# A change to a kernel

A Trainium2 kernel in raw Bass. Each change is traced through the code before it is run; then its result is given, and at the end why.

## The inputs

From the reference program:

~~~python
D_MODEL = 1024
BATCH = 1
SEQ = 128
DEPTH = 2
DEC_BATCH = 1
DEC_SEQ = 512
PAST_LEN = 128
GRID_W = 64
N_MOD = 9
D_FF = 2816
H_MLA = 8
QK_NOPE = 64
ROPE_DIM = 32
V_HD = 64
Q_LORA = 256
KV_LORA = 128
D_MLA = H_MLA * V_HD
MLA_SCALE = (QK_NOPE + ROPE_DIM) ** -0.5
H_RWKV = 4
RWKV_HD = 64
D_RWKV = H_RWKV * RWKV_HD
LORA_WA = 64
LORA_G = 128
RWKV_COLS = 3 * D_RWKV + 4 * LORA_WA + LORA_G
DECAY_SCALE = 0.6065306597126334
RWKV_GN_EPS = 64e-5
H_RET = 4
RET_DK = 64
RET_DV = 64
D_RET = H_RET * RET_DV
RET_CHUNK = 128
RET_COLS = 2 * H_RET * RET_DK + 3 * D_RET
RET_GN_EPS = 1e-5
D_MIX = D_MLA + D_RWKV + D_RET
IN_COLS = Q_LORA + KV_LORA + ROPE_DIM + RWKV_COLS + RET_COLS
ROPE_BASE = 10000.0
Q_BLOCK = 128
NORM_EPS = 1e-6
kernel_name = 'hybrid_mla_rwkv7_retention_prefix_dit_step'
_drawn_inputs = setup_inputs
def setup_inputs(seed: int = 0) -> dict:
    key = jax.random.key(seed)
    keys = jax.random.split(key, 40)
    counter = [0]
    def nk():
        kk = keys[counter[0]]
        counter[0] += 1
        return kk
    def nrm(shape, s=1.0):
        return s * jax.random.normal(nk(), shape, jnp.float32)
    def gain(shape):
        return 1.0 + nrm(shape, 0.05)
    rwkv_off = jnp.array([0.0, 0.0, 0.0, 0.0, 0.85, 1.0, 0.0, 1.0], jnp.float32)[None, :, None]
    rwkv_sc = jnp.array([0.5, 0.5, 0.5, 0.5, 0.05, 0.05, 0.1, 0.05], jnp.float32)[None, :, None]
    return {
        'x_prompt': nrm((BATCH, SEQ, D_MODEL)),
        'x_sample': nrm((DEC_BATCH, DEC_SEQ, D_MODEL)),
        'cache_mla_ckv': nrm((DEC_BATCH, DEPTH, PAST_LEN, KV_LORA)),
        'cache_mla_krope': nrm((DEC_BATCH, DEPTH, PAST_LEN, ROPE_DIM)),
        'state_rwkv': nrm((DEC_BATCH, DEPTH, 2, H_RWKV, RWKV_HD, RWKV_HD), 0.5),
        'state_ret': nrm((DEC_BATCH, DEPTH, 2, H_RET, RET_DK, RET_DV), 0.5),
        'c': nrm((DEC_BATCH, D_MODEL)),
        'c_ctx': nrm((D_MODEL,)),
        'norm_g': gain((DEPTH, 6, D_MODEL)),
        'w_mod': nrm((DEPTH, D_MODEL, N_MOD * D_MODEL), D_MODEL ** -0.5),
        'b_mod': nrm((DEPTH, N_MOD * D_MODEL), 0.02),
        'ffn_wi': nrm((DEPTH, 2, D_MODEL, 2 * D_FF), D_MODEL ** -0.5),
        'ffn_wo': nrm((DEPTH, 2, D_FF, D_MODEL), D_FF ** -0.5),
        'w_in': nrm((DEPTH, D_MODEL, IN_COLS), D_MODEL ** -0.5),
        'w_out': nrm((DEPTH, D_MIX, D_MODEL), D_MIX ** -0.5),
        'mla_norm_q': gain((DEPTH, Q_LORA)),
        'mla_norm_kv': gain((DEPTH, KV_LORA)),
        'mla_wq_up': nrm((DEPTH, Q_LORA, H_MLA * (QK_NOPE + ROPE_DIM)), Q_LORA ** -0.5),
        'mla_wkv_up': nrm((DEPTH, KV_LORA, H_MLA * (QK_NOPE + V_HD)), KV_LORA ** -0.5),
        'rwkv_mu': jax.random.uniform(nk(), (DEPTH, RWKV_COLS), jnp.float32),
        'rwkv_vec': rwkv_off + rwkv_sc * nrm((DEPTH, 8, D_RWKV)),
        'rwkv_lora_up': nrm((DEPTH, 4, LORA_WA, D_RWKV), 0.5 * LORA_WA ** -0.5),
        'rwkv_g_up': nrm((DEPTH, LORA_G, D_RWKV), LORA_G ** -0.5),
        'ret_gn': gain((DEPTH, 2, D_RET)),
    }
def setup_inputs(seed=0):
    import zlib
    import numpy as np
    out = dict(_drawn_inputs(seed))
    spreads = {}
    factors = {'cache_mla_ckv': 2.959, 'cache_mla_krope': 5.228, 'state_rwkv': 12.058, 'mla_norm_q': 8.0}
    for name, (base, spread) in spreads.items():
        noise = np.random.default_rng([zlib.crc32(name.encode()), seed]).standard_normal(out[name].shape)
        drawn = base * np.exp(spread * noise) if base else spread * noise
        out[name] = __import__('jax').numpy.asarray(drawn.astype(out[name].dtype))
    for name, factor in factors.items():
        out[name] = (out[name] * factor).astype(out[name].dtype)
    return out
~~~

## The kernel

This version passes the check below. Parts that the changes do not touch are left out, as marked.

~~~python
from contextlib import ExitStack
import numpy as np
import concourse.bass as bass
from concourse import mybir
F32 = mybir.dt.float32
F32R = mybir.dt.float32r
ALU = mybir.AluOpType
ACT = mybir.ActivationFunctionType
AX = mybir.AxisListType.X
P = 128
D = 1024
KD = D // P
DEPTH = 2
LAT, CTX, PAST = 512, 128, 128
TOK = LAT + CTX
NT = TOK // P
NL = LAT // P
D_FF = 2816
NF = D_FF // P
H_MLA, NOPE, ROPE, VHD = 8, 64, 32, 64
# ... lines 21 to 30 left out
SUBS = ("ffn", "mix", "ffn")
# ... lines 32 to 52 left out
LOW_SLOT = {"ffn": (10, 11, 13), "mix": (7, 8, 8)}
CUT_SLOT = {"ffn": (12, 14), "mix": (6, 7)}
GATE_SLOT = {"ffn": (5, 6, 7, 8), "mix": (4, 4, 5, 5)}
# ... lines 56 to 61 stand in the diff
def rw_col(t):
    return 1 + P * t if t < NL else 2 + LAT
C_GQ, C_GKV, C_MU, C_V4, C_V5, C_V6, C_AB, C_N = 0, 2, 3, 12, 14, 16, 18, 22
KK_BANK = (1, 3)
STATE_BANK = (7, 5, 7)
def flip(c):
    return 4 * (c % 2)
def wa_bank(c, d):
    return 6 + d if c == 0 else (5 + 2 * d) ^ flip(c - 1)
def side_bank(c, b):
# ... lines 72 to 83 left out
        self.at, self.end = start, start + size
# ... lines 85 to 89 left out
def build(nc, i, o):
    ctx = ExitStack()
    with ctx:
        base = (nc.sbuf_base + 127) // 128 * 128
        whole = Fixed(base, nc.sbuf_usable_end - base)
        def place(name, shape, at, dt=F32):
# ... lines 96 to 133 left out
        part_hi = [place(f"part_hi{s}", [P, HK, P], r_hi + at, F32R) for s, at in enumerate(part_at)]
        part_lo = [place(f"part_lo{s}", [P, HK, P], r_lo + at, F32R) for s, at in enumerate(part_at)]
# ... lines 136 to 141 left out
        sum3_lo = [place(f"sum3_lo{k}", [P, 2, HT], at, F32R)
                   for k, at in enumerate((at_gates + s_words, r_wor + 4 * s_words))]
        sums = [place(f"sums{b}", [P, HK, HT], r_act + 4 * 5 * D + b * s_words) for b in range(2)]
        f_p1, f_p5, f_u2, f_s2 = (place(name, [P, HT], at_sg + 4 * HT * n)
                                  for n, name in enumerate(("f_p1", "f_p5", "f_u2", "f_s2")))
# ... lines 147 to 167 left out
        PS = ctx.enter_context(nc.psum_tensor("PS", [P, 8, 512], F32))
# ... lines 169 to 309 left out
        sml = keep("sml", [P, 40])
# ... lines 311 to 332 left out
        Pm = keep("Pm", [P, 2, TOK], rb)
# ... lines 334 to 338 left out
        mx = keep("mx", [P, 40], rb)
        nb = keep("nb", [P, 40], rb)
        rsum = keep("rsum", [P, 40], rb)
# ... lines 342 to 390 left out
        kk = keep("kk", [P, 2, RWW], rb)
# ... lines 392 to 403 left out
        X = [keep(f"X{d}", [P, NH, P], rq) for d in range(2)]
# ... lines 405 to 432 left out
        GN = ((yc, sqg, gst), (yc2, sqg2, gst2))
        S = {}
        def stage(name, per):
            S[name] = Stage(ctx.enter_context(nc.semaphore(name)), per)
        def series(name, per, *names):
            s_ = ctx.enter_context(nc.semaphore(name))
            for turn, one in enumerate(names):
                S[one] = Stage(s_, per, turn, len(names))
        stage("mix_columns", 16)
        stage("mla_tables", 16 * 6)
        stage("mla_weights", 16)
        stage("ret_tables", 16 * 10)
        stage("lora_tables", 16 * 6)
        stage("rwkv_tables", 16 * 2)
        stage("finish_tables", 16 * 2)
        stage("rwkv_states", 16 * 2)
        stage("mix_stored", 16 * 4)
        for name, per in (("rs_q", 3), ("kr", 3), ("kr_all", 1), ("kr_rest", 3), ("q_mm", 8), ("q_top", 8),
                          ("q_rope", 24), ("k_mm", 4), ("k_even", 4), ("k_odd", 4), ("v_mm", 6),
                          ("v_out", 6), ("s_mm", 40), ("p_exp", 40), ("pv", 40)):
            stage(name, per)
        series("probs_turned", 40, "p_T5", "p_T")
        series("probs_turned_out", 40, "pt5", "pt")
        series("squares_gained", 1, "sq_qkv", "q_gained")
        series("mean_squares", 1, "ms_q", "ms_kv")
        series("kv_latent", 1, "rc_kv", "ckv")
        series("kv_sums", 1, "ss_qkv", "rt_kv")
        series("cached_kv", 1, "co_T", "co")
        series("row_maxima", 40, "s_max", "s_bias")
        series("attended", 5, "r_inv", "o_out")
        for name, per in (("rot_mm", 4), ("rot_sin", 4), ("rot_cos", 4), ("roped", 4), ("kt_T", 5), ("kt_out", 5),
                          ("v_decayed", 5), ("kv_mm", 5), ("kv_out", 5), ("ret_chain", 12), ("rs_mm", 5), ("rs_masked", 5),
                          ("q_decayed", 4), ("ro_mm", 5), ("ret_in", 2)):
            stage(name, per)
        for name, per in (("gn_sq", 10), ("gn_scaled", 10), ("g_silu", 1), ("g_gain", 5)):
            stage(name, per)
        series("gated", 5, "g_mul", "ret_o")
        series("gn_statistics", 10, "gn_sum", "gn_mean", "gn_centred")
        stage("gn_ss", 10)
        series("gn_rstd", 10, "gn_ms", "gn_rs")
        for name, per in (("mix_constants", 5), ("nbr_sum", 9), ("own_part", 9), ("shifted", 9), ("kk_inv", 4), ("lora_act", 2)):
            stage(name, per)
        series("chunk_tensor", 5, "wa_mm", "cs_mm", "tok_T")
        series("chunk_scalar", 5, "w_tanh", "a_tanh", "decays", "p_inv", "alpha_tok", "kappa_tok")
        series("chunk_vector", 5, "w_bias", "w_sig", "a_sig", "pc", "alpha", "rho", "b_a", "beta", "rk", "beta_tok", "v_tok",
               "bv")
        series("chunk_gpsimd", 5, "kd_a", "kd", "kd_sum", "kappa")
        series("solve_products", 5, "lb_mm0", "lb_mm1", "lk_mm0", "lk_mm1", "lv_mm0", "lv_mm1")
        series("masked_products", 5, "lm40", "lm41")
        series("chunk_rows_out", 5, "lb0", "lb1", "lko0", "lko1")
# ... lines 483 to 489 stand in the diff
        stage("t10", 30)
        stage("t11", 30)
        series("solve_results", 5, "gh_mm0", "gh_mm1", "fin_mm0", "fin_mm1", "yl_mm0", "yl_mm1")
        series("gh_out", 5, "gh0", "gh1")
        series("yl", 5, "yl_out0", "yl_out1")
        series("n", 5, "n_out0", "n_out1")
        series("mt_rg", 4, "mt_out0", "rg_out0", "mt_out1", "rg_out1")
        for d in range(2):
            for name, per in (("x", 50), ("xt", 10), ("dx_mm", 25)):
                stage(name + str(d), per)
        for name, per in (("gate_mm", 5), ("gate_out", 5), ("cols_T", 6), ("cols_out", 6)):
            stage(name, per)
        series("states", 3, "st_mm", "st_out")
        series("latent_y", 4, "y_mm", "y_sum")
        series("all_columns", 2, "all_T", "all_out")
        series("rwkv_finish", 5, "y_dirs", "y_gain", "y_bonus", "rwkv_o")
        def until(eng, l, name, k):
            if S[name].per * l + k > 0:
                eng.wait_ge(S[name].sem, S[name].value(l, k))
        def PP(bank, at, n):
            return PSF[:, bank * 512 + at:bank * 512 + at + n]
        def mix_tables(sp, l):
# ... lines 512 to 514 left out
            for dst, src in ((cosm[:], i["cosm"]), (sinm[:], i["sinm"]), (wk[:], i["wk"][l]), (wv[:], i["wv"][l]),
                             (ckvT[:, 0:PAST], i["ckvc"][l]), (krT[0:ROPE, 0:PAST], i["krc"][l])):
                sp.dma_start(dst, src).then_inc(S["mla_tables"].sem, 16)
        def mix_sync(sp, l):
# ... lines 519 to 522 left out
            for dst, src in ((permT[:], i["permT"]), (dmask[:], i["dmask"]), (xi[:], i["xi"]), (zeta[:], i["zeta"]),
                             (gch[:], i["gch"]), (rgn[:], i["rgn"][l]),
                             (Rall[:, 0, 0, :, :], i["st_ret"][l][:, 0]), (Rall[:, NL - 1, 1, :, :], i["st_ret"][l][:, 1])):
                sp.dma_start(dst, src).then_inc(S["ret_tables"].sem, 16)
            until(sp, l, "q_rope", 24)
            until(sp, l, "co", 1)
            for dst, src in ((cosr[:], i["cosr"]), (sinr[:], i["sinr"])):
                sp.dma_start(dst, src).then_inc(S["ret_tables"].sem, 16)
# ... lines 531 to 536 left out
            for dst, src in ((v01[:], i["v01"][l]), (upw[:], i["upw"][l]), (upa[:], i["upa"][l]), (hsel[:], i["hsel"]),
                             (tri[:], i["tri"]), (lvl[:], i["lvl"])):
                sp.dma_start(dst, src).then_inc(S["lora_tables"].sem, 16)
            until(sp, l, "ret_o", 5)
            for dst, src in ((id64[:], i["id64"]), (mask2[:], i["mask2"])):
                sp.dma_start(dst, src).then_inc(S["rwkv_tables"].sem, 16)
            until(sp, l, "o_out", 5)
            until(sp, l, "mix_stored", 48)
            for dst, src in ((STa[:, 0, 0, :, :], i["st_rwkv"][l][:, 0]),
                             (STa[:, NL - 1, 1, :, :], i["st_rwkv"][l][:, 1])):
                sp.dma_start(dst, src).then_inc(S["rwkv_states"].sem, 16)
            until(sp, l, "wa_mm", 5)
            until(sp, l, "w_bias", 5)
            for dst, src in ((gup[:], i["gup"][l]), (v7[:], i["v7"][l])):
                sp.dma_start(dst, src).then_inc(S["finish_tables"].sem, 16)
# ... lines 552 to 555 left out
        def split(bank, rows=P):
            return ((0, 384, PSF[0:rows, bank * 512 + P:bank * 512 + 512]),
                    (384, TOK, PSF[0:rows, bank * 512 + 512:bank * 512 + 768]))
        def mix_squares(pe, l):
            until(pe, l, "sq_qkv", 1)
            pe.wait_ge(s_me, MOD_FIRST + 1 + MOD_STAGES.index(3 * l + 1))
# ... lines 562 to 568 left out
        def mix_tensor(pe, l):
            n = 3 * l + 1
            def keys(hp, b):
                for c in range(2):
                    mm = pe.matmul(PP(b, P, 384) if c == 0 else PP(b + 1, 0, 384), wk[:, hp * P:(hp + 1) * P],
# ... lines 574 to 605 left out
            vals(4, 2)
            until(pe, l, "v_out", 2)
            vals(5, 3)
# ... lines 609 to 615 stand in the diff
                else:
                    until(pe, l, "v_out", 6)
                    query_out(1)
# ... lines 619 to 627 left out
                    for a, z, dst in split(b):
                        mm = pe.matmul(dst, q, KT[0:96, h, a:z], start=True, stop=True)
                else:
# ... lines 631 to 637 stand in the diff
                    pe.transpose(PP(2 * (x_ % 2), 0, P), Pm[:, x_ % 2, 4 * P:5 * P], ident[:]).then_inc(S["p_T5"].sem, 1)
                for kt in range(4 if t < NL else 1):
# ... lines 640 to 649 stand in the diff
                        at = slice(half * 64, (half + 1) * 64)
                        mm = pe.matmul(PS[at, 5, h * VHD:(h + 1) * VHD],
                                       PT[:, x_ % 2, kt * P + half * 64:kt * P + (half + 1) * 64],
                                       V[:, kt if t < NL else 5, h * VHD:(h + 1) * VHD], start=(kt == 0),
                                       stop=(kt == nk - 1))
                mm.then_inc(S["pv"].sem, 1)
# ... lines 656 to 673 left out
            def kv(t):
# ... lines 675 to 678 left out
                for h in range(NH):
                    ft, pr = divmod(h, 2)
# ... lines 681 to 684 left out
            def ret_scores(t):
# ... lines 686 to 689 left out
                for h in range(NH):
                    ft, pr = divmod(h, 2)
                    r = slice(pr * HD, (pr + 1) * HD)
# ... lines 693 to 695 left out
            def ret_out(t):
# ... lines 697 to 700 left out
                def dst(d, h):
                    ft, pr = divmod(h, 2)
                    return PS[:, 6 + pr, (2 * d + ft) * HD:(2 * d + ft + 1) * HD]
                for d in range(2):
                    for h in range(NH):
                        for at in (slice(0, 64), slice(64, P)):
                            mm = pe.matmul(dst(d, h)[at], Sm[:, h, d, at], retv[:, t, h * HD:(h + 1) * HD],
                                           start=(d == 0 and h < 2), stop=(t == NL and d == 1 and h >= 2))
                if t < NL:
                    for d in range(2):
                        for h in range(NH):
                            ft, pr = divmod(h, 2)
                            r = slice(pr * HD, (pr + 1) * HD)
# ... lines 714 to 716 left out
            def beside(x_):
# ... lines 718 to 720 left out
                if x_ == 5:
                    query_out(7)
                    pe.transpose(PS[:, 6, 0:P], ckvT[:, PAST + LAT:PAST + TOK], ident[:])
                    pe.transpose(PS[:, 6, P:P + ROPE], mz[0:ROPE, 3, LAT:TOK], ident[0:ROPE, 0:ROPE])\
# ... lines 725 to 731 left out
                if 0 <= x_ - OUT_STEP < 2 * NT:
                    t, part = divmod(x_ - OUT_STEP, 2)
                    if part == 0:
                        ret_scores(t)
                    else:
                        ret_out(t)
                if x_ == 30:
# ... lines 739 to 748 stand in the diff
            scores(1)
            for x_ in range(40):
                if x_ < 5:
                    if x_ in (1, 3):
# ... lines 753 to 764 left out
        def first_half_out(a_, l, q):
            n, j = 3 * l + 1, q % 2
            a_.wait_ge(s_in, u0(n) + q + 1)
            src = PP(3 * j, P, TOK)
            if q < 2 or q in (6, 7):
                dst = {0: mz[:, 0, :], 1: mz[:, 2, :], 6: rqk[:, 0, :], 7: rqk[:, 2, :]}[q]
                a_.activation(dst, src, ACT.Copy).then_inc(s_ea, 1)
            elif q < 8:
                f = {2: RW_R, 3: RW_K, 4: RW_V, 5: RW_ZW}[q]
                a_.activation(rwz[:, f, 1:1 + LAT], src[:, 0:LAT], ACT.Copy)
                a_.activation(rwz[:, f, 2 + LAT:2 + TOK], src[:, LAT:TOK], ACT.Copy).then_inc(s_ea, 1)
            elif q == 8:
                a_.activation(rwz[:, RW_ZG, 1:1 + 384], src[:, 0:384], ACT.Copy).then_inc(s_ea, 1)
# ... lines 778 to 783 left out
        def mix_scalar_ahead(a_, l, q):
# ... lines 785 to 790 left out
            if q == 7:
                until(a_, l, "sq_qkv", 1)
                for k in range(2):
                    m = a_.activation(mz[:, k, :], mz[:, k, :], ACT.Copy, scale=mcol[:, C_GQ + k:C_GQ + k + 1])
# ... lines 795 to 802 left out
        def mix_scalar(a_, l, first_cuts):
# ... lines 804 to 820 left out
            top(1, 0)
            vals(4)
# ... lines 823 to 837 stand in the diff
                    until(a_, l, "p_T5", x_ + 1)
                    a_.activation(PT[:, x_ % 2, 512:TOK], PP(2 * (x_ % 2), 0, P), ACT.Copy).then_inc(S["pt5"].sem, 1)
# ... lines 840 to 842 left out
            def beside(x_):
# ... lines 844 to 855 left out
                t, part = divmod(x_ - OUT_STEP - 2, 2)
                if part == 0 and 0 <= t < NT:
# ... lines 858 to 861 left out
                    lora_tanh(a_, l, RW_ZG)
                if x_ == 29:
                    key_squares(a_, l)
                if x_ == 32:
                    prep_scalar(a_, l, 0, 0)
                if x_ in (35, 36):
                    prep_scalar(a_, l, 0, x_ - 34)
            until(a_, l, "rs_q", 3)
            probs(0)
            for x_ in range(40):
                if x_ < 5:
                    top(x_ + 3, 6)
# ... lines 874 to 891 left out
        def gn_square(a_, l, x_):
# ... lines 893 to 895 left out
            yc_, sqg_, _ = GN[x_ // NT]
            a_.activation(sqg_[:, x_ % 2, :], yc_[:, x_ % 2, :], ACT.Square).then_inc(S["gn_sq"].sem, 1)
        def second_half_out(v_, l, q):
# ... lines 899 to 908 left out
            elif q < 8:
                f = {2: RW_R + 1, 3: RW_K + 1, 4: RW_V + 1, 5: RW_ZA}[q]
                v_.tensor_copy(rwz[:, f, 1:1 + GA[1]], hi_)
                v_.tensor_copy(rwz[:, f, 1 + GA[1]:1 + LAT], lo_[:, 0:P])
                v_.tensor_copy(rwz[:, f, 2 + LAT:2 + TOK], lo_[:, P:2 * P]).then_inc(s_eb, 1)
            elif q == 8:
                v_.tensor_copy(rwz[:, RW_ZG, 1 + 384:1 + LAT], PS[:, 3 * j + 1, 0:P])
                v_.tensor_copy(rwz[:, RW_ZG, 2 + LAT:2 + TOK], PS[:, 3 * j + 1, P:2 * P]).then_inc(s_eb, 1)
            else:
                dst = retv if q == 11 else gts[:, :, (q - 9) * 256:(q - 8) * 256]
                v_.tensor_copy(dst[:, 2:5, :], PP(3 * j + 1, 0, 768).rearrange("p (t n) -> p t n", t=3)).then_inc(s_eb, 1)
        def gn_stats(v_, l, x_, src):
            yc_, _, gst_ = GN[x_ // NT]
            sl = x_ % 2
            v_.reduce_sum(gst_[:, sl, 0, :].rearrange("p (q r) -> p q r", r=2), src, AX).then_inc(S["gn_sum"].sem, 1)
# ... lines 924 to 926 left out
            v_.tensor_tensor(yc_[:, sl, :].rearrange("p (q r v) -> p q r v", r=2, v=HD), src,
# ... lines 928 to 930 left out
        def gn_squares(v_, l, x_):
            _, sqg_, gst_ = GN[x_ // NT]
            until(v_, l, "gn_sq", x_ + 1)
            v_.reduce_sum(gst_[:, x_ % 2, 2, :], sqg_[:, x_ % 2, :].rearrange("p (g v) -> p g v", v=HD), AX)\
                .then_inc(S["gn_ss"].sem, 1)
        def gn_scale(v_, l, x_):
            yc_, _, gst_ = GN[x_ // NT]
# ... lines 938 to 941 left out
        def mix_vector_ahead(v_, l, q):
            n = 3 * l + 1
            mm_ = lambda name, k: until(v_, l, name, k)
            if q == 8:
                mod_write(v_, MOD_STAGES.index(n), *MOD_SHARES[n])
            if q == 9:
                mm_("ss_qkv", 1)
                v_.tensor_scalar(sml[:, 0:NT], PS[:, 6, 0:NT], 1.0 / QL, NORM_EPS, ALU.mult, ALU.add)\
                    .then_inc(S["ms_q"].sem, 1)
                v_.tensor_scalar(rtmp[:], PP(6, P, TOK), 1.0 / KVL, NORM_EPS, ALU.mult, ALU.add).then_inc(S["ms_kv"].sem, 1)
# ... lines 952 to 962 left out
        def mix_vector(v_, l, first_cuts):
# ... lines 964 to 987 left out
                .then_inc(S["kr_all"].sem, 1)
            q_rope(0, 6)
# ... lines 990 to 1005 stand in the diff
                    .then_inc(S["o_out"].sem, 1)
            def rope_sin(f):
# ... lines 1008 to 1010 left out
                v_.tensor_tensor(rot[:, f % 2, :], PP(6, P, TOK), sinr[:], ALU.mult).then_inc(S["rot_sin"].sem, 1)
# ... lines 1012 to 1043 left out
            def beside(x_):
# ... lines 1045 to 1057 left out
                t, part = divmod(x_ - OUT_STEP, 2)
                if part == 0 and 0 <= t < NT:
                    masked(t)
                if part == 0 and 0 < t <= NT:
                    gn_squares(v_, l, t - 1)
                if part == 1 and 0 <= t < NT:
# ... lines 1064 to 1066 left out
                    gn_stats(v_, l, t, PS[:, 6:8, 0:256].rearrange("p r (q v) -> p q r v", v=HD))
                if part == 1 and 0 < t < NT:
                    finish(t - 1)
# ... lines 1070 to 1086 stand in the diff
                    zg_sigmoid(v_, l)
            until(v_, l, "rs_q", 3)
            row_max(0)
            row_max(1)
# ... lines 1091 to 1102 stand in the diff
            until(po, l, "gn_ss", x_ + 1)
            po.tensor_scalar(gst_[:, x_ % 2, 2, :], gst_[:, x_ % 2, 2, :], 1.0 / HD, eps, ALU.mult, ALU.add)\
                .then_inc(S["gn_ms"].sem, 1)
            until(po, l, "gn_ms", x_ + 1)
            po.tensor_tensor(gst_[:, x_ % 2, 3, :], gst_[:, x_ % 2, 2, :], powe[:], ALU.pow).then_inc(S["gn_rs"].sem, 1)
        def mix_gpsimd(po, l):
            until(po, l, "ms_q", 1)
            po.tensor_tensor(sml[:, 8:8 + NT], sml[:, 0:NT], powe[:, 0:NT], ALU.pow).then_inc(S["rs_q"].sem, 1)
            until(po, l, "rs_q", 1)
            po.tensor_scalar(sml[:, 16:16 + NT], sml[:, 8:8 + NT], MLA_SCALE, None, ALU.mult).then_inc(S["rs_q"].sem, 2)
# ... lines 1113 to 1156 left out
        def rows(h):
            return slice((h % 2) * HD, (h % 2 + 1) * HD)
        def shift_scalar(a_, l, f):
            until(a_, l, "mix_constants", 5)
            until(a_, l, "nbr_sum", f + 1)
            a_.activation(rwz[:, f, 1:RWW - 1], rwz[:, f, 1:RWW - 1], ACT.Copy, scale=mcon[:, 0, f:f + 1])\
# ... lines 1163 to 1175 left out
        def shift_gpsimd(po, l):
# ... lines 1177 to 1181 left out
            po.tensor_scalar(sml[:, 32:34], mcol[:, C_V5:C_V5 + 2], -1.0, 1.0, ALU.mult, ALU.add)\
# ... lines 1183 to 1186 left out
            po.memset(rwz[:, :, 1 + LAT:2 + LAT], 0.0)
            po.memset(rwz[:, :, RWW - 2:RWW], 0.0).then_inc(S["mix_constants"].sem, 1)
        def key_sums(pe, l):
            until(pe, l, "kk_sq", 1)
            until(pe, l, "lora_tables", 96)
            until(pe, l, "gn_centred", 5)
            for t in range(NT):
                for ft in range(2):
# ... lines 1195 to 1208 stand in the diff
            mm.then_inc(S["kk_back"].sem, 1)
        def prep_tensor(pe, l, c, part):
            cols = slice(rw_col(c), rw_col(c) + P)
            if part == 0:
# ... lines 1213 to 1220 left out
                for d in range(2):
                    r, bank = rows(d), wa_bank(c, d)
                    pe.matmul(PS[:, bank, 0:DR], rwz[r, RW_ZW, cols], upw[r, :], start=True, stop=True)
                    for ft in range(2):
                        mm = pe.matmul(PS[:, bank, DR + ft * P:DR + (ft + 1) * P], upa[r, ft * P:(ft + 1) * P],
                                       rwz[r, RW_ZA, cols], start=True, stop=True)
                mm.then_inc(S["wa_mm"].sem, 1)
            elif part == 1:
                until(pe, l, "w_sig", c + 1)
                if c == 0:
                    until(pe, l, "a_tanh", 1)
                if c:
                    until(pe, l, "lko0", c)
                for d in range(2):
                    for ft in range(2):
                        mm = pe.matmul(PS[:, cs_bank(c) + d, ft * 256:(ft + 1) * 256],
                                       sgw[:, d * DR + ft * P:d * DR + (ft + 1) * P], tri[:, d, :], start=True,
                                       stop=True)
                mm.then_inc(S["cs_mm"].sem, 1)
            elif part == 2:
                until(pe, l, "alpha", c + 1)
                until(pe, l, "kappa", c + 1)
# ... lines 1243 to 1249 stand in the diff
                        pe.transpose(PS[:, side_bank(c, 0), at], E[c % 2][:, d, ft, 0, :], ident[:])
                        pe.transpose(PS[:, side_bank(c, 2), at], kd[:, d, ft, :], ident[:])
            else:
                until(pe, l, "beta", c + 1)
                until(pe, l, "rk", c + 1)
                for d in range(2):
                    for ft in range(2):
                        at = slice((2 * d + ft) * P, (2 * d + ft + 1) * P)
                        pe.transpose(PS[:, side_bank(c, 1), at], ab[:, d, ft, :], ident[:])
                for ft in range(2):
                    pe.transpose(PS[:, side_bank(c, 3), ft * P:(ft + 1) * P], rwz[:, RW_V + ft, cols], ident[:])
# ... lines 1261 to 1263 left out
        def rwkv_tensor(pe, l):
            def prep(c, part):
                prep_tensor(pe, l, c, part)
            def inner(c, which, d):
                s = c % 2
                src, name = ((ab, "lb"), (kd, "lk"))[which]
# ... lines 1270 to 1275 left out
                else:
                    until(pe, l, "o_out", 5)
# ... lines 1278 to 1281 left out
                for h in range(NH):
                    r = rows(h)
                    bank = (2 * d + h % 2 + (0 if which else 4)) ^ flip(c)
                    mm = pe.matmul(PS[:, bank, (h // 2) * 256:(h // 2 + 1) * 256],
                                   src[r, d, h // 2, :], E[s][r, d, h // 2, :, :], start=True, stop=True)
                mm.then_inc(S[f"{name}_mm{d}"].sem, 1)
            def group(bank, width, lhs, rhs):
                for h in range(NH):
                    mm = pe.matmul(PS[:, bank, h * width:(h + 1) * width], lhs(h), rhs(h), start=True, stop=True)
                return mm
            def halves_of(dst, lhs, rhs, start=True, stop=True):
                for half in (slice(0, 64), slice(64, P)):
                    mm = pe.matmul(dst[half], lhs[:, half], rhs, start=start, stop=stop)
                return mm
            def blocks(bank, lhs, rhs):
                for h in range(NH):
                    for j in range(4):
                        at = slice(j * QUAD, (j + 1) * QUAD)
# ... lines 1300 to 1302 left out
            def pairs(d):
                return [tuple(slice(j * QUAD, (j + 1) * QUAD) for j in ((2 * q, 2 * q + 1) if d == 0 else (2 * q + 1, 2 * q)))
# ... lines 1305 to 1549 left out
        def mix_turn(pe, l, t):
# ... lines 1551 to 1557 left out
            for k in range(KD):
                src = mla_o[:, t, k * P:(k + 1) * P] if k < 4 else Yls[:, t, (k - 4) * P:(k - 3) * P] if k < 6 \
# ... lines 1560 to 1573 left out
        def prep_scalar(a_, l, c, part):
            s = c % 2
            if part == 0:
                if c:
                    for d in range(2):
                        until(a_, l, f"lb_mm{d}", c)
                    until(a_, l, "tok_T", c)
                until(a_, l, "w_bias", c + 1)
                a_.activation(sgw[:], sgw[:], ACT.Tanh, scale=0.5).then_inc(S["w_tanh"].sem, 1)
                for d in range(2):
                    for ft in range(2):
                        q = 2 * d + ft
                        m = a_.activation(ab[:, d, ft, :], PS[:, wa_bank(c, d), DR + ft * P:DR + (ft + 1) * P], ACT.Tanh,
                                          bias=half[:, q:q + 1], scale=0.5)
                m.then_inc(S["a_tanh"].sem, 1)
            elif part == 1:
                until(a_, l, "cs_mm", c + 1)
                if c >= 2:
                    for d in range(2):
                        until(a_, l, f"rg_out{d}", c - 1)
                        until(a_, l, f"fin_mm{d}", c - 1)
                if c == 0:
                    until(a_, l, "ret_o", 5)
                m = a_.activation(E[s][:].rearrange("p d f e t -> p (d f e t)"), PP(cs_bank(c), 0, 1024), ACT.Exp)
                m.then_inc(S["decays"].sem, 1)
            elif part == 2:
                if c:
                    until(a_, l, "kappa", c)
                    until(a_, l, "beta", c)
                a_.activation(Pinv[:].rearrange("p d f t -> p (d f) t"),
                              PP(cs_bank(c), 0, 1024).rearrange("p (q e t) -> p q e t", q=4, e=2)[:, :, 1, :],
                              ACT.Exp, scale=-1.0).then_inc(S["p_inv"].sem, 1)
            else:
                until(a_, l, "tok_T", c + 1)
                if c >= 2:
                    for d in range(2):
                        until(a_, l, f"gh_mm{d}", c - 1)
                        until(a_, l, f"fin_mm{d}", c - 1)
                for d in range(2):
                    m = a_.activation(R[s][d][:, :, 0:HD],
                                      PS[:, side_bank(c, 0), d * DR:(d + 1) * DR].rearrange("p (h k) -> p h k", h=NH), ACT.Copy)
                m.then_inc(S["alpha_tok"].sem, 1)
                a_.activation(kptok[:, s, :, :], PS[:, side_bank(c, 2), :].rearrange("p (d n) -> p d n", d=2), ACT.Copy)\
                    .then_inc(S["kappa_tok"].sem, 1)
        def rwkv_scalar(a_, l, first_cuts):
# ... lines 1619 to 1623 left out
            def beside(lv):
# ... lines 1625 to 1628 left out
                if 0 <= t < 3:
# ... lines 1630 to 1634 left out
                    cols = slice(t * P, (t + 1) * P)
# ... lines 1636 to 1664 left out
            def diagonal(c):
                until(a_, l, "x0", 10 * c + 10)
                until(a_, l, "gh_mm0", c)
                for q in range(4):
                    at = slice(q * QUAD, (q + 1) * QUAD)
# ... lines 1670 to 1726 left out
        def key_inverses(v_, l):
            until(v_, l, "kk_inv", 2)
            v_.tensor_scalar(kn[:], kn[:], 1e-12, None, ALU.add).then_inc(S["kk_inv"].sem, 1)
            until(v_, l, "kk_inv", 3)
# ... lines 1731 to 1739 stand in the diff
        def level_packs(v_, l):
            until(v_, l, "four", 1)
            for d in range(2):
                v_.reduce_sum(packed[:, d, :, :], lvl[:, 1 - d, 2:5, :].rearrange("p l (j c) -> p l c j", c=QUAD), AX)
            v_.reduce_sum(stack32, ident[:].rearrange("p (j c) -> p c j", c=QUAD), AX).then_inc(S["packed"].sem, 1)
# ... lines 1745 to 1747 left out
        def prep_vector(v_, l, c, part):
            mm_ = lambda name, k: until(v_, l, name, k)
            s = c % 2
            cols = slice(rw_col(c), rw_col(c) + P)
            bc = lambda t: t.unsqueeze(1).broadcast_to([P, 2, 2, P])
            if part == 0:
# ... lines 1754 to 1760 left out
                for d in range(2):
                    at = slice(d * DR, (d + 1) * DR)
                    m = v_.tensor_tensor(sgw[:, at], PS[:, wa_bank(c, d), 0:DR], v01[:, at], ALU.add)
                m.then_inc(S["w_bias"].sem, 1)
            elif part == 1:
                mm_("w_tanh", c + 1)
                v_.tensor_scalar(sgw[:], sgw[:], 0.5, 0.5, ALU.mult, ALU.add).then_inc(S["w_sig"].sem, 1)
                mm_("a_tanh", c + 1)
                v_.tensor_scalar(ab[:], ab[:], 0.5, 0.5, ALU.mult, ALU.add).then_inc(S["a_sig"].sem, 1)
            elif part == 2:
# ... lines 1771 to 1774 left out
                v_.tensor_tensor(E[s][:, :, :, 0, :], E[s][:, :, :, 0, :], bc(kk[:, :, cols]), ALU.mult)\
                    .then_inc(S["alpha"].sem, 1)
            elif part == 3:
                v_.tensor_tensor(E[s][:, :, :, 1, :], E[s][:, :, :, 1, :], bc(rwz[:, RW_R:RW_R + 2, cols]), ALU.mult)\
# ... lines 1779 to 1781 left out
                v_.tensor_tensor(ab[:], ab[:], bc(kk[:, :, cols]), ALU.mult).then_inc(S["b_a"].sem, 1)
# ... lines 1783 to 1787 left out
                for ft in range(2):
                    m = v_.scalar_tensor_tensor(out=rk[:, ft, :], in0=rk[:, ft, :],
                                                scalar=mcol[:, C_V6 + ft:C_V6 + ft + 1],
                                                in1=rwz[:, RW_R + ft, cols], op0=ALU.mult, op1=ALU.mult)
                m.then_inc(S["rk"].sem, 1)
            elif part == 4:
# ... lines 1794 to 1807 left out
        def rwkv_vector(v_, l, first_cuts):
# ... lines 1809 to 1811 left out
            def prep(c, part):
                prep_vector(v_, l, c, part)
# ... lines 1814 to 1975 left out
        def rwkv_gpsimd(po, l):
            until(po, l, "mix_constants", 5)
            until(po, l, "lora_tables", 96)
            def prep(c):
                cols = slice(rw_col(c), rw_col(c) + P)
# ... lines 1981 to 2044 left out
        def mod_fold(dve, p, slot, z):
# ... lines 2046 to 2051 left out
            dve.reduce_sum(mred[:, slot:slot + 2, z, :],
                           mturn.rearrange("p (u b k) -> p u b k", u=2, k=QUAD), AX).then_inc(s_mr, 1)
# ... lines 2054 to 2069 left out
        def _(sp):
            for dst, src in ((csil, i["ccol"]), (ident, i["ident"]), (bmod, i["bmod"]), (ngc, i["ngc"])):
                sp.dma_start(dst[:], src).then_inc(s_const, 16)
            def load_wi(n, unit, j):
                l, s = divmod(n, 3)
                src = i["win"][l] if SUBS[s] == "mix" else i["wi"][2 * l + s // 2]
# ... lines 2076 to 2078 left out
                sp.dma_start(wi[:, j, :, :].rearrange("p k n -> p (k n)"),
                             src[bass.ds(unit, 1)].rearrange("a p n -> p (a n)")).then_inc(s_wi[j], 16)
# ... lines 2081 to 2100 left out
            def load_wo(n, b):
                l, s = divmod(n, 3)
                src = i["wout"][l] if SUBS[s] == "mix" else i["wo"][2 * l + s // 2]
# ... lines 2104 to 2108 left out
                sp.dma_start(wo[:, V % 2, :, :].rearrange("p k n -> p (k n)"),
                             src[b % 2][OUT_ORDER[SUBS[s]][(b // 2) % OUT_UNITS[SUBS[s]]]]).then_inc(s_wo[V % 2], 16)
# ... lines 2111 to 2149 left out
        def _(pe):
# ... lines 2151 to 2346 left out
        def _(act_):
# ... lines 2348 to 2352 left out
            def square_x(n, t):
# ... lines 2354 to 2358 left out
                act_.activation(out, x[:, t, :], ACT.Square, accum_out=stat[:, 0, t:t + 1]).then_inc(s_sq, 1)
            def h_lower(n, t):
# ... lines 2361 to 2366 left out
                for k in range(4):
                    a = act_.activation(h32[:, t % 2, k, :], PS[:, turn_bank(n, t), k * P:(k + 1) * P], ACT.Identity,
                                        bias=modc[:, shift + k, z:z + 1], scale=affA[:, k, z:z + 1])
# ... lines 2370 to 2410 left out
            def square_y(n, t):
                act_.wait_ge(s_y, 5 * n + t + 1)
                both = PSF[:, OUT_BANK[t] * 512:(OUT_BANK[t] + 2) * 512]
                act_.activation(both, both, ACT.Square, accum_out=stat[:, 2, t:t + 1]).then_inc(s_ysq, 1)
# ... lines 2415 to 2421 left out
            def sum_high(n, m):
# ... lines 2423 to 2430 left out
                if m == 3:
                    act_.wait_ge(s_mm, 2 * MOD_FIRST + MOD_STAGES.index(n) + 1)
# ... lines 2433 to 2594 left out
        def _(dve):
            dve.memset(ones[:], 1.0).then_inc(s_one, 1)
            dve.wait_ge(s_const, 16 * 4)
            dve.reduce_sum(fold[:], ident[:].rearrange("p (a f) -> p f a", f=QUAD), AX).then_inc(s_one, 1)
# ... lines 2599 to 2689 left out
            def sum_low(n, m):
                dve.wait_ge(s_sh, 4 * fast_before(n) + m)
                src = sums[(m - 1) % 2]
# ... lines 2693 to 2891 left out
        def _(pool):
# ... lines 2893 to 2963 left out
def mix_layouts(a, r):
# ... lines 2965 to 3007 left out
    tiles = lambda v: v.reshape(DEPTH, -1, P).transpose(0, 2, 1)
# ... lines 3009 to 3019 left out
        ft, rws = h // 2, slice((h % 2) * HD, (h % 2 + 1) * HD)
# ... lines 3021 to 3088 left out
~~~

## The check

Each version is built for the chip and then run in the instruction-level simulator with its race detector on. The run must end, and the outputs must be finite and agree with the reference within bounds. A version can fail by a data race, a semaphore race, a deadlock, NaN or inf, wrong values, a read of memory that it has not written, or a refusal by the build. The simulator fills memory that was never written with NaN and refuses most reads of bytes that still belong to an earlier tile. The race detector takes semaphore waits and drains, with what follows from them, as order. Queue order serves between TensorE's matmuls and transposes, except in the row-tile case below; on another engine it does not order a compute instruction's write after an earlier compute instruction's read, whatever the distance. It also counts as data races, when nothing orders them, two engines on one PSUM bank and 32-partition quadrant, reads included; two matmuls from different row tiles of one tiling mode into one bank and quadrant; and two Pool instructions in which different Q7 cores both read or both write the same 16 partitions, the cores being counted from each operand's start partition. A wait on an engine's compute instruction covers its earlier compute instructions. Most reads of SBUF or PSUM bytes last written under another tensor's name are refused, padding included.

## Change 1, to the kernel above

~~~diff
--- before.py
+++ after.py
@@ -56,6 +56,10 @@
 OUT_ORDER = {"ffn": tuple(range(NF // 2)), "mix": (0, 1, 3, 2)}
 LOAD_SLOT = {"ffn": 6, "mix": 3}
 ROT_STEP, TURN_STEP, OUT_STEP = 9, 14, 20
+TILE_ORDER = (0, 1, 4, 2, 3)
+STEPS = [(t, h) for t in TILE_ORDER for h in range(H_MLA)]
+TILE_END = {t: max(n for n, (u, _) in enumerate(STEPS) if u == t) + 1 for t in range(NT)}
+OUT_TILES = sorted(TILE_END, key=lambda t: TILE_END[t])
 RW_R, RW_K, RW_V, RW_ZW, RW_ZA, RW_ZG = 0, 2, 4, 6, 7, 8
 NRW = 9
 RWW = 644
@@ -483,7 +487,7 @@
         series("chunk_masks", 5, "lk0", "lk1", "lbm0", "lbm1", "lkm0", "lkm1")
         series("level_tables", 1, "four", "packed", "zg_sig")
         series("key_sums", 1, "kk_sq", "kk_ss")
-        series("keys_normed", 2, "kk_back", "kk")
+        series("keys_normed", 3, "kk_back", "kk")
         series("horner", 15, "b_mm0", "b_mm1")
         series("lak_v", 5, "lv0", "lv1")
         series("level_lx", 25, "t1_mm0", "t1_mm1")
@@ -609,7 +613,7 @@
             query_out(0)
             query(2, 6)
             def scores(x_):
-                t, h = divmod(x_, H_MLA)
+                t, h = STEPS[x_]
                 if x_ >= 2:
                     until(pe, l, "p_exp", x_ - 1)
                     until(pe, l, "pt5", x_ - 1)
@@ -631,7 +635,7 @@
                     mm = pe.matmul(PP(b, P, P), q, KT[0:96, h, PAST + LAT:], start=True, stop=True)
                 mm.then_inc(S["s_mm"].sem, 1)
             def turn(x_):
-                t = x_ // H_MLA
+                t = STEPS[x_][0]
                 until(pe, l, "p_exp", x_ + 1)
                 until(pe, l, "pt", x_)
                 if t < NL:
@@ -640,10 +644,10 @@
                     mm = pe.transpose(PP(4, kt * P, P), Pm[:, x_ % 2, kt * P:(kt + 1) * P], ident[:])
                 mm.then_inc(S["p_T"].sem, 1 if t < NL else 2)
             def values(x_):
-                t, h = divmod(x_, H_MLA)
+                t, h = STEPS[x_]
                 until(pe, l, "pt", x_ + 1)
                 if t and h == 0:
-                    until(pe, l, "o_out", t)
+                    until(pe, l, "o_out", TILE_ORDER.index(t))
                 nk = 5 if t < NL else 1
                 for kt in range(nk):
                     for half in range(2):
@@ -739,10 +743,8 @@
                     key_sums(pe, l)
                 if x_ == 31:
                     prep_tensor(pe, l, 0, 0)
-                if x_ == 32:
-                    key_norms(pe, l, range(NL))
-                if x_ == 34:
-                    key_norms(pe, l, (NL,))
+                if x_ in (33, 34, 36):
+                    key_norms(pe, l, (33, 34, 36).index(x_))
                 if x_ == 35:
                     prep_tensor(pe, l, 0, 1)
             scores(0)
@@ -823,15 +825,16 @@
             vals(5)
             top(2, 6)
             def probs(x_):
-                t = x_ // H_MLA
+                t, h = STEPS[x_]
+                c = H_MLA * t + h
                 until(a_, l, "s_bias", x_ + 1)
                 if x_ >= 2:
                     until(a_, l, "p_T", x_ - 1)
                 w = TOK if t < NL else P
-                a_.activation(Pm[:, x_ % 2, 0:w], PP(2 * (x_ % 2), P, w), ACT.Exp, bias=nb[:, x_:x_ + 1],
-                              scale=sml[:, 16 + t:17 + t], accum_out=rsum[:, x_:x_ + 1]).then_inc(S["p_exp"].sem, 1)
+                a_.activation(Pm[:, x_ % 2, 0:w], PP(2 * (x_ % 2), P, w), ACT.Exp, bias=nb[:, c:c + 1],
+                              scale=sml[:, 16 + t:17 + t], accum_out=rsum[:, c:c + 1]).then_inc(S["p_exp"].sem, 1)
             def pt(x_):
-                t = x_ // H_MLA
+                t = STEPS[x_][0]
                 if x_ >= 2:
                     until(a_, l, "pv", x_ - 1)
                 if t < NL:
@@ -990,16 +993,17 @@
             q_rope(1, 0)
             q_rope(2, 6)
             def row_max(x_):
-                t = x_ // H_MLA
+                t, h = STEPS[x_]
+                c = H_MLA * t + h
                 mm_("s_mm", x_ + 1)
-                v_.reduce_max(mx[:, x_:x_ + 1], PP(2 * (x_ % 2), P, TOK if t < NL else P), AX).then_inc(S["s_max"].sem, 1)
+                v_.reduce_max(mx[:, c:c + 1], PP(2 * (x_ % 2), P, TOK if t < NL else P), AX).then_inc(S["s_max"].sem, 1)
                 mm_("s_max", x_ + 1)
-                v_.tensor_scalar(nb[:, x_:x_ + 1], mx[:, x_:x_ + 1], sml[:, 16 + t:17 + t], -1.0, ALU.mult, ALU.mult)\
+                v_.tensor_scalar(nb[:, c:c + 1], mx[:, c:c + 1], sml[:, 16 + t:17 + t], -1.0, ALU.mult, ALU.mult)\
                     .then_inc(S["s_bias"].sem, 1)
             def out(t):
-                mm_("pv", 8 * (t + 1))
+                mm_("pv", TILE_END[t])
                 v_.reciprocal(rinv[:, 8 * t:8 * t + 8], rsum[:, 8 * t:8 * t + 8]).then_inc(S["r_inv"].sem, 1)
-                mm_("r_inv", t + 1)
+                mm_("r_inv", OUT_TILES.index(t) + 1)
                 v_.tensor_tensor(mla_o[:, t, :].rearrange("p (h v) -> p h v", v=VHD),
                                  PS[:, 5, :].rearrange("p (h v) -> p h v", v=VHD),
                                  rinv[:, 8 * t:8 * t + 8].unsqueeze(2).broadcast_to([P, H_MLA, VHD]), ALU.mult)\
@@ -1070,17 +1074,19 @@
                 if x_ == 30:
                     key_roots(v_, l)
                 if x_ == 31:
-                    key_inverses(v_, l)
                     prep_vector(v_, l, 0, 0)
                     finish(NT - 1)
                 if x_ == 32:
-                    keys_normed(v_, l, 0)
+                    key_inverses(v_, l)
+                if x_ in (33, 35):
+                    keys_normed(v_, l, x_ // 2 - 16)
                 if x_ == 34:
                     prep_vector(v_, l, 0, 1)
-                if x_ == 35:
-                    keys_normed(v_, l, 1)
-                if x_ in (36, 37):
-                    prep_vector(v_, l, 0, x_ - 34)
+                if x_ == 36:
+                    prep_vector(v_, l, 0, 2)
+                if x_ == 37:
+                    keys_normed(v_, l, 2)
+                    prep_vector(v_, l, 0, 3)
                 if x_ == 38:
                     level_packs(v_, l)
                 if x_ == 39:
@@ -1091,12 +1097,13 @@
             for x_ in range(40):
                 if x_ < 5:
                     q_rope(x_ + 3, 6)
-                if x_ and x_ % 8 == 0:
-                    out(x_ // 8 - 1)
+                for t in OUT_TILES:
+                    if x_ == TILE_END[t]:
+                        out(t)
                 if x_ + 2 < 40:
                     row_max(x_ + 2)
                 beside(x_)
-            out(4)
+            out(OUT_TILES[-1])
             rwkv_vector(v_, l, first_cuts)
         def gn_pool(po, l, x_, eps):
             gst_ = GN[x_ // NT][2]
@@ -1195,14 +1202,15 @@
                     at = 4 * t + 2 * ft
                     mm = pe.matmul(PS[:, 6, at:at + 2], kk[:, ft, rw_col(t):rw_col(t) + P], hsel[:], start=True, stop=True)
             mm.then_inc(S["kk_ss"].sem, 1)
-        def key_norms(pe, l, tiles):
-            if tiles[0] == 0:
+        def key_norms(pe, l, part):
+            if part:
+                until(pe, l, "kk", part)
+            else:
                 until(pe, l, "kk_inv", 4)
-            else:
-                until(pe, l, "kk", 1)
+                until(pe, l, "o_out", OUT_TILES.index(NL) + 1)
             for ft in range(2):
-                for t in tiles:
-                    bank, at = (KK_BANK[ft], t * P) if t < NL else (KK_BANK[0], ft * P)
+                for t in range(2 * part, min(2 * part + 2, NT)):
+                    bank, at = KK_BANK[ft], 256 + t % 2 * P
                     for h in (2 * ft, 2 * ft + 1):
                         mm = pe.matmul(PS[rows(h), bank, at:at + P], kn[:, 4 * t + h:4 * t + h + 1].broadcast_to([P, HD]),
                                        ident[:], start=True, stop=True)
@@ -1243,7 +1251,7 @@
                 until(pe, l, "decays", c + 1)
                 until(pe, l, "p_inv", c + 1)
                 if c == 0:
-                    until(pe, l, "kk", 2)
+                    until(pe, l, "kk", 3)
                 for d in range(2):
                     for ft in range(2):
                         at = slice((2 * d + ft) * P, (2 * d + ft + 1) * P)
@@ -1731,9 +1739,10 @@
             v_.reciprocal(kn[:], kn[:]).then_inc(S["kk_inv"].sem, 1)
         def keys_normed(v_, l, part):
             until(v_, l, "kk_back", part + 1)
-            cols = slice(rw_col(0), rw_col(0) + LAT) if part == 0 else slice(rw_col(NL), rw_col(NL) + P)
+            width = 2 * P if part < 2 else P
+            cols = slice(rw_col(2 * part), rw_col(2 * part) + width)
             for ft in range(2):
-                src = PS[:, KK_BANK[ft], :] if part == 0 else PS[:, KK_BANK[0], ft * P:(ft + 1) * P]
+                src = PS[:, KK_BANK[ft], 256:256 + width]
                 m = v_.scalar_tensor_tensor(out=kk[:, ft, cols], in0=rwz[:, RW_K + ft, cols],
                                             scalar=mcol[:, C_V4 + ft:C_V4 + ft + 1], in1=src, op0=ALU.mult, op1=ALU.mult)
             m.then_inc(S["kk"].sem, 1)
~~~

### Trace

1. Hunks in order.
- Constants: `TILE_ORDER` (0,1,4,2,3), `STEPS`, `TILE_END`, `OUT_TILES`. The context tile 4 moves from steps 32–39 to steps 16–23.
- `keys_normed` series: per-layer count 2 becomes 3.
- `scores`, `turn`, `values`: tile taken from `STEPS`; the `o_out` wait uses `TILE_ORDER.index(t)`.
- PE `beside`: `key_norms` at steps 33, 34, 36 with parts 0, 1, 2.
- ACT `probs`: columns c = 8t+h of `nb` and `rsum`; `pt`: tile taken from `STEPS`.
- DVE `row_max`, `out`: the same columns; waits by `TILE_END` and `OUT_TILES`.
- DVE `beside`: `key_inverses` at 32, `keys_normed` at 33, 35, 37; `prep_vector` part 2 at 36, part 3 at 37.
- DVE loop: `out(t)` when x_ equals `TILE_END[t]`; `out(OUT_TILES[-1])` last.
- `key_norms`: PSUM banks 1 and 3, columns 256–511, two tiles a part, new waits on `kk` and `o_out`.
- `prep_tensor` part 2: `kk` wait 2 becomes 3.
- `keys_normed`: reads columns 256 up of banks 1 and 3.

2. The tables by hand. Steps 0–7 are tile 0, 8–15 tile 1, 16–23 tile 4, 24–31 tile 2, 32–39 tile 3. `TILE_END` is {0:8, 1:16, 2:32, 3:40, 4:24}, and `OUT_TILES` is [0,1,4,2,3]. DVE runs out(0) at 8, out(1) at 16, out(4) at 24, out(2) at 32, out(3) after the loop. Step 40 never occurs in the loop, so out(3) runs once.

3. Does `values` reuse bank 5 early? Step 16 waits `o_out` 2, so out(0) and out(1) are done. Step 24 waits 3 and step 32 waits 4. Each counts exactly the earlier `out` calls. `mm_("r_inv", OUT_TILES.index(t) + 1)` gives 1 to 5 in call order. Those counts agree.

4. Columns: out(4) reads `rsum[:, 32:40]`, and `probs` at steps 16–23 writes c = 32+h, the same columns. `nb` uses c in both `row_max` and `probs`, and `mx` uses c in `row_max`. The biases are written before they are read, under `s_bias`.

5. Does the context tile in the middle break the paired counts? Context `turn` adds 2 to `p_T`, standing in for the absent `p_T5`. At step 24 the next `p_T5` continues from a full pair. The ACT counterpart for a context `pt` is left out, but it faces the same per-step sum. `scores(24)` waits `p_exp` 23, so the exp of step 22 has left bank 0. Closed as far as the printed lines go.

6. Does the chain of key parts deadlock? PE 33 needs `kk_inv` 4, from DVE 32. DVE 33 needs `kk_back` 1, from PE 33. PE 34 needs `kk` 1, from DVE 33. DVE 35 needs `kk_back` 2 from PE 34; PE 36 needs `kk` 2 from DVE 35; DVE 37 needs `kk_back` 3. `row_max(35)` on DVE 33 needs `scores(35)`, a PE iteration-33 job by the `x_ + 2` pattern. No cycle shows in the printed lines. Three `kk_back` and three `kk` increments match the new count.

7. Shapes: part 0 writes tiles 0,1 at columns 256 and 384; part 1 tiles 2,3; part 2 tile 4 at 256. `keys_normed` reads 256 columns for parts 0 and 1, from `rw_col(0)`=1 and `rw_col(2)`=257, and 128 for part 2 from `rw_col(4)`=514. `rwz` width is 644, so all lies inside. One PSUM tensor input per DVE instruction, legal.

8. Now the banks. The old placement used banks 1 and 3 at steps 32 and 34, while the context tile occupied them: context scores are `PP(b, P, P)`, in banks 0 and 2 only. Steps 32–39 are now latent tile 3. By `split`, latent scores fill bank b columns 128–511 and bank b+1 columns 0–255, with b = 2·(x_%2) as `PP(2 * (x_ % 2), P, w)` reads it. So even steps use banks 0,1 and odd steps 2,3. Columns 256–511 are byte-disjoint, but the Trainium skill's PSUM page says two engines on one bank and quadrant collide even on disjoint columns, reads included, and the check counts it. Each access therefore needs order against bank 1 and 3 users.

9. Take `key_norms(0)` on PE at step 33. It writes bank 1 (ft 0) and bank 3 (ft 1), over all four quadrants by the two `rows(h)`. `scores(34)` has put step 34 into banks 0,1. Who still reads bank 1? First `row_max(34)`, on DVE in iteration 32, ahead of `beside(32)`. `kk_inv` 4 comes from `key_inverses` in that `beside(32)`, later on DVE, so waiting on it covers `row_max(34)`. That reader is closed.

10. The second reader is ACT's `probs(34)`: `a_.activation(Pm[:, 0, 0:640], PP(0, P, 640), ACT.Exp, ...)`, which reads bank 0 from 128 and bank 1 to 255. It waits `s_bias` 35 and `p_T` 33, the latter met by `turn(32)`. Neither comes after `key_norms(0)`. Has PE waited for `p_exp` 35? `turn(33)` waits `p_exp` 34, `scores(35)` waits `p_exp` 34. The first waits that ask 35 are `turn(34)` and `scores(36)`, of iteration 34. The two waits of `key_norms(0)`: `kk_inv` 4 comes from DVE, and `o_out` 3 is out(4) of step 24, far older. So PE writing bank 1 and ACT reading bank 1 have nothing between them.

11. Could the hidden PE loop lines (753–764) order this? No `turn` precedes the loop in the printed lines, and the step-x work of `turn` and `scores(x_ + 2)` follows the DVE pattern. If `beside` falls after `scores(35)`, bank 3 is also exposed: `row_max(35)` may be reading it while ft 1 writes. If it falls before, bank 1 against `probs(34)` remains. Two steps are always in flight in the alternating bank pairs, so no placement in iteration 33 frees both.

12. The readers side. `keys_normed(0)` on DVE at 33 reads banks 1 and 3 after `kk_back` 1. ACT's `probs(34)` reads bank 1 and `probs(35)` reads bank 3; DVE waits `s_mm` 36 in `row_max(35)` and no `p_exp`. `probs(35)` starts after `s_bias` 36, which precedes `keys_normed(0)` on DVE, so the two reads of bank 3 are unordered. `scores(36)` in bank 1 likewise waits only `p_exp` 35 and `pt5` 35, not `kk` 1, unless `key_norms(1)`, which does wait `kk` 1, stands ahead of it. `keys_normed(1)` at 35 and `keys_normed(2)` at 37 repeat the pattern against `probs(37)` and `probs(39)`, bank 3.

13. Remaining places. `prep_vector(…, 2)` at 36 uses only tile 0 of `kk`, normed at 33. The cs banks and any GpSimd wait on `kk` are left out, so nothing is claimed there.

14. Weighing: the tile reordering and its counts look sound, and values would probably be right if timing were kind. The key-norm products share banks 1 and 3 with the live latent scores, with no wait on `p_exp`. The first conflict expected is `key_norms(0)` against ACT's exp of step 34 in bank 1, and it does not depend on schedule luck under an ordering-based detector. The forecast is a data race by PSUM bank.

Verdict before the run: it fails with a data race (chance of passing: 8 in 100).

### Result

The version failed with a data race.

~~~text
PsumBankConflict: PSUM bank conflict (core 0): PE WRITE(PS) and the earlier Activation READ(PS) both use PSUM bank 1, partitions 0-31, and nothing orders them: the earlier instruction is Activation instruction #465 and engine PE is only synchronized with Activation instructions through #463.
Prior Instruction I-24809 : ACT Activation wait:S[probs_turned]>=66 out=[dt.float32@Pm_146_set:[[1280, 128], [1, 640]], dt.float32@rsum_152_set+26:[[40, 128], [1, 1]]] in=[dt.float32@PS_set+128:[[4096, 128], [1, 640]], dt.float32@nb_151_set+26:[[40, 128], [1, 1]], dt.float32@sml_131_set+19:[[40, 128], [1, 1]], 0] func=ActivationFunctionType.Exp  update:S[p_exp]++1
Current Instruction I-6597 :  PE Matmult wait:S[attended]>=6 out=[dt.float32@PS_set+768:[[4096, 64], [1, 128]]] in=[dt.float32@ident_50_set:[[128, 128], [1, 128]], dt.float32@kn_155_set:[[20, 128], [0, 64]]] start_tensor_calc=True stop_tensor_calc=True tile_size=(128, 64) tile_position=(0, 0) 
~~~

## Trying a fix

Step 10 found it: `rsum` offset 26 makes Activation #465 the exp of step 34, and `attended>=6` marks `key_norms(0)`. Banks 1 and 3 never fall free, so the products need banks 6 and 7, between `a_tanh` and `prep_tensor(pe, l, 0, 1)`.

~~~diff
--- before.py
+++ after.py
@@ -67,5 +67,5 @@
     return 1 + P * t if t < NL else 2 + LAT
 C_GQ, C_GKV, C_MU, C_V4, C_V5, C_V6, C_AB, C_N = 0, 2, 3, 12, 14, 16, 18, 22
-KK_BANK = (1, 3)
+KK_BANK = (6, 7)
 STATE_BANK = (7, 5, 7)
 def flip(c):
@@ -744,7 +744,7 @@
                 if x_ == 31:
                     prep_tensor(pe, l, 0, 0)
-                if x_ in (33, 34, 36):
-                    key_norms(pe, l, (33, 34, 36).index(x_))
-                if x_ == 35:
+                if x_ in (33, 34, 35):
+                    key_norms(pe, l, x_ - 33)
+                if x_ == 36:
                     prep_tensor(pe, l, 0, 1)
             scores(0)
@@ -868,6 +868,6 @@
                 if x_ == 32:
                     prep_scalar(a_, l, 0, 0)
-                if x_ in (35, 36):
-                    prep_scalar(a_, l, 0, x_ - 34)
+                if x_ in (36, 37):
+                    prep_scalar(a_, l, 0, x_ - 35)
             until(a_, l, "rs_q", 3)
             probs(0)
@@ -1079,6 +1079,6 @@
                 if x_ == 32:
                     key_inverses(v_, l)
-                if x_ in (33, 35):
-                    keys_normed(v_, l, x_ // 2 - 16)
+                if x_ in (33, 34, 35):
+                    keys_normed(v_, l, x_ - 33)
                 if x_ == 34:
                     prep_vector(v_, l, 0, 1)
@@ -1086,5 +1086,4 @@
                     prep_vector(v_, l, 0, 2)
                 if x_ == 37:
-                    keys_normed(v_, l, 2)
                     prep_vector(v_, l, 0, 3)
                 if x_ == 38:
@@ -1208,5 +1207,5 @@
             else:
                 until(pe, l, "kk_inv", 4)
-                until(pe, l, "o_out", OUT_TILES.index(NL) + 1)
+                until(pe, l, "a_tanh", 1)
             for ft in range(2):
                 for t in range(2 * part, min(2 * part + 2, NT)):
@@ -1238,4 +1237,5 @@
                 if c == 0:
                     until(pe, l, "a_tanh", 1)
+                    until(pe, l, "kk", 3)
                 if c:
                     until(pe, l, "lko0", c)
~~~

`a_tanh` 1 follows both readers of the products of `prep_tensor(pe, l, 0, 0)`; `kk` orders the three parts, and `kk` 3 holds back the cumulative sums, likely also in banks 6 and 7. Each PE wait names DVE or ACT work of an earlier step, so no cycle is expected. The risk lies in left-out lines: a buffer reused while tile 3 still runs, or a wait that assumes the old steps. A pass is more likely than not. Chance of passing: 66 in 100.

The patched version passed the check.

The patched version passed in the simulator and was not run on a chip. The patch cures the fault: the products leave the score banks. "Banks 1 and 3 never fall free" is too strong: context scores at steps 16–23 use banks 0 and 2. Moving `prep_tensor(pe, l, 0, 1)` behind `kk` 3 guesses at the left-out `cs_bank`; that hunk was not tested alone. It runs that call and its exps one step later.

## Why change 1 failed

The check counts two engines on one PSUM bank and 32-partition quadrant as a race when nothing orders them, reads included, so disjoint columns do not help.

The kernel before the change ran context steps at 32–39, whose scores lie in banks 0 and 2. Step 31's bank 3 was covered by `scores(33)` waiting `p_exp` 32, if PE issues that call at step 31 by the `x_ + 2` pattern; those loop lines are left out.

A run on the chip would go wrong if the two overlapped: the Trainium skill's PSUM page has matmul and ScalarE collisions raise an error and corrupt reads, disjoint columns included.

The trace in hindsight. The forecast was right. Step 10 decided it, and step 9 rightly closed `row_max(34)`. One false detail: step 8's "The old placement used banks 1 and 3 at steps 32 and 34"; at 34 the old call was for tile NL alone, which used `KK_BANK[0]`, bank 1 only. Step 11 rests on left-out loop lines, and step 5 partly on left-out lines of `pt`. Step 12's second conflict, DVE `keys_normed` reads against ACT exps, is not shown by the run, whose message reports one conflict only; the patched version lacks it, its products being in banks 6 and 7.

To carry over. When a reordering changes which tile is live beside borrowed PSUM columns, list the banks and 32-partition quadrants that its scores touch at each step, and find what orders the accesses of different engines to one bank and quadrant, reads and writes alike, even where the columns are disjoint.
